# A change to a kernel

A Trainium2 kernel in raw Bass. Each change is traced through the code before it is run; then its result is given, and at the end why.

## The inputs

From the reference program:

~~~python
D_MODEL = 1024
BATCH = 1
SEQ = 512
DEPTH = 2
CTX_LEN = 256
GRID_W = 64
Q_BLOCK = 128
ROPE_THETA = 10000.0
EPS = 1e-6
F_GROUPS = 4
F_GROUP_DIM = 128
F_WIDTH = F_GROUPS * F_GROUP_DIM
MLA_HEADS = 8
MLA_Q_RANK = 256
MLA_KV_RANK = 256
MLA_NOPE_DIM = 64
MLA_ROPE_DIM = 32
MLA_QK_DIM = MLA_NOPE_DIM + MLA_ROPE_DIM
MLA_V_DIM = 64
MLA_WIDTH = MLA_HEADS * MLA_V_DIM
GQA_HEADS = 8
GQA_KV_HEADS = 2
GQA_GROUP = GQA_HEADS // GQA_KV_HEADS
GQA_HEAD_DIM = 64
GQA_WIDTH = GQA_HEADS * GQA_HEAD_DIM
GQA_KV_WIDTH = GQA_KV_HEADS * GQA_HEAD_DIM
N_BRANCHES = 3
D_FF = 4 * D_MODEL
N_MOD = 6
KV_COLS = MLA_KV_RANK + MLA_ROPE_DIM + 2 * GQA_KV_WIDTH
KV_SPLITS = (MLA_KV_RANK, MLA_KV_RANK + MLA_ROPE_DIM, MLA_KV_RANK + MLA_ROPE_DIM + GQA_KV_WIDTH)
REST_SPLITS = (F_WIDTH, F_WIDTH + MLA_Q_RANK, F_WIDTH + MLA_Q_RANK + GQA_WIDTH)
IN_COLS = KV_COLS + F_WIDTH + MLA_Q_RANK + GQA_WIDTH + N_BRANCHES * D_MODEL
HEAD_DIM = 64
N_A_LAYERS = DEPTH // 2
MEM_HEADS = 4
def setup_inputs(seed=0):
    out = dict(first_inputs(seed))
    for name, value in second_inputs(seed + 1).items():
        if name != "x":
            out[name + "_2"] = value
    return out
def setup_inputs(seed=0):
    import zlib
    import numpy as np
    out = dict(_drawn_inputs(seed))
    spreads = {}
    factors = {'ctx': 7.273,
     'b_ada': 4.072,
     'b_gate': 8.0,
     'mla_q_g': 8.0,
     'mla_kv_g': 8.0,
     'w_uq': 6.29,
     'w_uk': 6.879,
     'gqa_q_g': 8.0,
     'gqa_k_g': 8.0,
     'a_norm_2': 3.991,
     'a_q_norm_2': 8.0,
     'a_k_norm_2': 7.757,
     'a_lambda_q1_2': 3.689,
     'a_subln_2': 7.095,
     'kv_norm_2': 8.0,
     'b_norm_2': 8.0,
     'mem_norm_2': 8.0,
     'mem_q_norm_2': 8.0,
     'mem_k_norm_2': 8.0}
    for name, (base, spread) in spreads.items():
        noise = np.random.default_rng([zlib.crc32(name.encode()), seed]).standard_normal(out[name].shape)
        drawn = base * np.exp(spread * noise) if base else spread * noise
        out[name] = __import__('jax').numpy.asarray(drawn.astype(out[name].dtype))
    for name, factor in factors.items():
        out[name] = (out[name] * factor).astype(out[name].dtype)
    return out
~~~

## The kernel

This version passes the check below. Parts that the changes do not touch are left out, as marked.

~~~python
from collections import namedtuple
from contextlib import ExitStack, contextmanager
import itertools
from math import sqrt
import numpy as np
import concourse.bass as bass
from concourse import mybir
F32 = mybir.dt.float32
F32R = mybir.dt.float32r
I32 = mybir.dt.int32
ALU = mybir.AluOpType
ACT = mybir.ActivationFunctionType
AX_X = mybir.AxisListType.X
ds = bass.ds
P = 128
D = 1024
KD = D // P
S, M = 512, 256
T = S + M
XT, CT, NT = S // P, M // P, T // P
DEPTH = 2
EPS = 1e-6
H = 8
NOPE, ROT, QK = 64, 32, 96
HD = 64
KVH = 2
# ... lines 27 to 30 left out
GATE_COL = QG_COL + 512
# ... lines 32 to 35 left out
HEADS = 2 * H
SLOTS = 2
SLOT = 36 * P
# ... lines 39 to 42 left out
MEM_H = 4
# ... lines 44 to 52 left out
        self.sem, self.n = sem, 0
class Chain:
    def __init__(self, sem):
        self.sem, self.base, self.k = sem, 0, 0
# ... lines 57 to 73 left out
def bc(ap, axis, n):
    v = ap.unsqueeze(axis)
    shape = list(v.shape)
    shape[axis] = n
    return v.to_broadcast(shape)
def build(nc, A, out):
    ctx = ExitStack()
    with ctx:
        def sb(name, *shape, dt=F32):
            return ctx.enter_context(nc.sbuf_tensor(name, [P, *shape], dt))
        places = {}
# ... lines 85 to 87 left out
        def rounded_view(name, within, at, *shape):
            return nc.alloc_sbuf_tensor_at(name, [P, *shape], F32R, offset=places[within] + 4 * at)
        def signal(name):
            return Signal(ctx.enter_context(nc.semaphore(name)))
# ... lines 92 to 96 left out
        X = placed("X", NT, D)
        HT = placed("HT", KD, T)
        ring = [placed(f"ring{s}", SLOT) for s in range(SLOTS)]
        U = placed("U", 34128)
        ident = sb("ident", P)
        rope = sb("rope", XT, 96)
        modc = sb("modc", DEPTH, 6 * KD, 2)
        bgate = sb("bgate", 2, 3 * KD)
        gcol = sb("gcol", 4)
        grow = sb("grow", 2, HD)
        stat = sb("stat", 448)
        cst = sb("cst", 4)
        pick = sb("pick", 2, 2)
        def view(at, *shape):
            n = int(np.prod(shape))
            v = U[:, at:at + n]
            if len(shape) == 2:
                return v.rearrange("p (a b) -> p a b", b=shape[1])
            if len(shape) == 3:
                return v.rearrange("p (a b c) -> p a b c", b=shape[1], c=shape[2])
            return v
        P1 = view(0, NT, GATE_COL)
        O = view(0, NT, D)
        MIX = view(0, KD, T)
        at_ot = NT * GATE_COL
        OT = view(at_ot, KD, T)
# ... lines 123 to 129 stand in the diff
        G_ROWS = view(at_ft + 2 * D, 2, D)
        at_xn = at_ft + 4 * D
        XN = view(at_xn, D)
        XN_SPARE = view(at_ft, D)
        ps = ctx.enter_context(nc.psum_tensor("ps", [P, 8, 512], F32))
        x_d = nc.dram_tensor("x_scratch", (P, XT, D), F32).ap()
        hi_d = nc.dram_tensor("hi_scratch", (P, KD, T), F32).ap()
        mod_d = nc.dram_tensor("mod_scratch", (DEPTH, 2, 6 * D), F32).ap()
        LO = [rounded_view(f"w_lo{s}", f"ring{s}", 0, SLOT) for s in range(SLOTS)]
        HT_LO = rounded_view("ht_lo", "HT", 0, KD, T)
        ring_full = [signal(f"ring_full{s}") for s in range(SLOTS)]
        mm_done = signal("mm_done")
        evac_done = signal("evac_done")
# ... lines 143 to 158 left out
        hi_stored = signal("hi_stored")
# ... lines 160 to 199 left out
        o_taken = signal("o_taken")
        ones_ready = signal("ones_ready")
# ... lines 202 to 207 stand in the diff
        mac_loaded = [signal(f"mac_loaded{i}") for i in range(2)]
        mac_freed = signal("mac_freed")
# ... lines 210 to 216 left out
        credited = [mm_done, evac_done, act_done, dve_done, xn_ready, scores_ready, o_done]
        dve_chain = Chain(ctx.enter_context(nc.semaphore("dve_chain")))
        act_chain = Chain(ctx.enter_context(nc.semaphore("act_chain")))
        streams = []
        def stream(n, parts, issue):
# ... lines 222 to 224 left out
        def slot(s, k, n, at=0):
            return ring[s][:, at:at + k * n].rearrange("p (k n) -> p k n", n=n)
        def columns(w, k, width, base=0):
            def issue(sp, s, load):
                return [sp.dma_start(slot(s, k, width), rows(w, k)[:, :, ds(load * width + base, width)])]
            return issue
        def parts(hi_l, lo_l, hi_r, lo_r):
            return [(hi_l, hi_r), (hi_l, lo_r), (lo_l, hi_r)]
# ... lines 233 to 235 left out
                def _(act):
                    for k in range(KD):
                        act.activation(hi[:, k, 0:n], src[:, k, 0:n], ACT.Copy).then_inc(act_done.sem, 1)
                @b.vector
                def _(dve):
                    for k in range(KD):
                        dve.wait_ge(act_done.sem, act_done.n + k + 1)
                        last = dve.tensor_tensor(lo[:, k, 0:n], src[:, k, 0:n], hi[:, k, 0:n].bitcast(F32), ALU.subtract)
                    dve_chain.link(dve, last)
# ... lines 245 to 249 left out
        at_stream = [0]
        def first_loads(sp, wait):
            if at_stream[0] < len(streams):
                _, _, issue = streams[at_stream[0]]
                for s in range(SLOTS):
                    wait(s)
                    for d in issue(sp, s, s):
                        d.then_inc(ring_full[s].sem, 16)
        def gemm(G, mms, evac, depth, split=None, join=True, ready=None, loads=None, macs=None, behind=None, between=None, pieced=None, given=False, beside=None, middle=None):
            n, parts, issue = streams[at_stream[0]]
            at_stream[0] += 1
            with block(join) as b:
                @b.sync
                def _(sp):
                    for i in range(n // 2 - 1):
                        for s in range(SLOTS):
                            if macs:
                                macs.sp(sp, i * 2 + s)
                            sp.wait_ge(mm_done.sem, i * (2 * G) + mm_done.n + (s + 1) * G)
                            for d in issue(sp, s, i * 2 + s + 2):
                                d.then_inc(ring_full[s].sem, 16)
                    def free(s, then=None):
# ... lines 272 to 275 left out
                        sp.wait_ge(mm_done.sem, mm_done.n + (n - 1 + s) * G)
# ... lines 277 to 281 left out
                def _(pe):
                    def body(i):
                        for s in range(SLOTS):
                            pe.wait_ge(ring_full[s].sem, i * (16 * parts) + ring_full[s].n + 16 * parts)
                            for g in range(G):
# ... lines 287 to 307 left out
                                last.then_inc(mm_done.sem, 1)
                    loop(n, body)
                evac(b, n)
                if split:
                    name, cols, hi, pieces, *more = split
                    scale = more[0] if more else (None, None)
                    cols = cols if isinstance(cols, tuple) else (cols, cols)
                    def splitter(eng):
                        def body(i):
                            for s in range(SLOTS):
# ... lines 318 to 321 left out
                                one = cst[:, 1:2].to_broadcast([P, cols[s] // pieces])
# ... lines 323 to 377 left out
                    sp.dma_start(rope[:, :, :], A["rope"].rearrange("(t p) c -> p t c", p=P)).then_inc(loaded.sem, 16)
                @b.scalar
                def _(act):
                    cc = stat[:, 0:16].rearrange("p (k c) -> p k c", c=2)
                    with nc.allow_non_contiguous_dma("columns of the conditionings"):
                        act.dma_start(cc[:, :, 0:1], A["c"].rearrange("a (k p) -> p k a", p=P)).then_inc(c_loaded.sem, 16)
                        act.dma_start(cc[:, :, 1:2], A["c_ctx"].rearrange("(k p a) -> p k a", p=P, a=1)).then_inc(c_loaded.sem, 16)
                    act.wait_ge(c_loaded.sem, 32)
                    act.activation(stat[:, 16:32], stat[:, 0:16], ACT.Silu).then_inc(sil_ready.sem, 1)
                @b.gpsimd
                def _(pool):
                    for sg in credited:
                        pool.sem_inc(sg.sem, CREDIT)
                @b.vector
                def _(dve):
                    dve.memset(cst[:, 0:1], EPS)
                    dve.memset(cst[:, 1:2], 1.0)
                    for i in range(2):
                        for j in range(2):
                            dve.memset(pick[:, i, j:j + 1], 1.0 if i == j else 0.0)
# ... lines 398 to 403 left out
                def _(pe):
                    pe.wait_ge(bias_loaded.sem, 48)
                    for l in range(DEPTH):
                        last = pe.transpose(ps[:, 7, l * 6 * KD:(l + 1) * 6 * KD], BIAS[0:6 * KD, l, :],
                                            ident[0:6 * KD, 0:6 * KD])
                    last.then_inc(bias_turned.sem, 1)
                @b.vector
                def _(dve):
                    dve.wait_ge(bias_turned.sem, 1)
                    turned = ps[:, 7, 0:DEPTH * 6 * KD].rearrange("p (l j) -> p l j", l=DEPTH)
                    for c in range(2):
                        for part in range(6):
                            js = slice(part * KD, (part + 1) * KD)
                            last = dve.tensor_scalar(modc[:, :, js, c], turned[:, :, js], float(part % 3 == 1), None, ALU.add)
                    dve_chain.link(dve, last)
# ... lines 419 to 439 left out
                def _(dve):
                    dve.wait_ge(mod_turned.sem, 1)
                    m = modc[:, 0, 0:2 * KD, :]
                    dve.tensor_tensor(m, m, ps[:, 7, 0:4 * KD].rearrange("p (a b) -> p a b", b=2),
                                      ALU.add).then_inc(mod_ready.sem, 1)
# ... lines 445 to 447 left out
        class Macs:
            done = 0
# ... lines 450 to 493 left out
            def pieces(self, dve, slot_index, q0, q1):
# ... lines 495 to 547 left out
                def _(sp):
                    with nc.allow_non_contiguous_dma("columns of small parameters"):
                        for part in range(2):
                            sp.dma_start(bgate[:, part, :], A["b_gate"][l].rearrange("(j p) -> p j", p=P)).then_inc(loaded.sem, 16)
                        sp.dma_start(gcol[:, 0:2], A["mla_kv_g"][l].rearrange("(j p) -> p j", p=P)).then_inc(loaded.sem, 16)
                        sp.dma_start(gcol[:, 2:4], A["mla_q_g"][l].rearrange("(j p) -> p j", p=P)).then_inc(loaded.sem, 16)
                    sp.dma_start(grow[:, 0, :], A["gqa_q_g"][l].partition_broadcast(P)).then_inc(loaded.sem, 16)
                    sp.dma_start(grow[:, 1, :], A["gqa_k_g"][l].partition_broadcast(P)).then_inc(loaded.sem, 16)
                    sp.wait_ge(loaded.sem, loaded.n + 96)
# ... lines 557 to 615 left out
        def place_tile(act, p, l, part, t, bank, n=KD):
            who = 0 if t < XT else 1
            tokens = slice(t * P, (t + 1) * P)
# ... lines 619 to 624 left out
        def round_tile(act, p, t, n=None):
            tokens = slice(t * P, (t + 1) * P)
            act.wait_ge(turn_taken.sem, p.taken + (t if n is None else n) + 1)
            act.activation(HT_HI[:, :, tokens], HT[:, :, tokens], ACT.Copy).then_inc(hi_ready.sem, 1)
        def place_in_halves(act, p, l, part, t, bank):
            who = 0 if t < XT else 1
            tokens = slice(t * P, (t + 1) * P)
# ... lines 632 to 645 left out
        def rest_in_halves(dve, p, l, t):
            tokens = slice(t * P, (t + 1) * P)
            for half in range(2):
# ... lines 649 to 654 left out
                rest = dve.tensor_tensor(HT_LO[:, ks, tokens], HT[:, ks, tokens], HT_HI[:, ks, tokens].bitcast(F32),
                                         ALU.subtract)
                rest.then_inc((ht_ready if half else late_lo).sem, 1)
        def gain_tile(act, p, n, t, bank):
            tokens = slice(t * P, (t + 1) * P)
# ... lines 660 to 664 left out
        def rest_tile(pool, p, t, n=None):
            tokens = slice(t * P, (t + 1) * P)
# ... lines 667 to 676 left out
        def first_ht():
            p = tile_pass(NT, NT)
            ada_biases()
            with block(False) as b:
                @b.vector
                def _(dve):
                    for t in range(NT):
                        if t == 0:
                            dve.wait_ge(x_loaded.sem, 16)
                        if t == XT:
                            dve.wait_ge(ctx_loaded.sem, 16)
                        spread(dve, p, t, EPS, t)
                        dve.tensor_scalar(XNS[:, t, :], X[:, t, :], MV[:, t, 0:1], RSTD[:, t:t + 1],
                                          ALU.subtract, ALU.mult).then_inc(xn_ready.sem, 1)
                @b.scalar
                def _(act):
# ... lines 693 to 696 left out
                    for t in range(NT):
# ... lines 698 to 700 left out
                        if t == 4:
                            act.wait_ge(ring_full[0].sem, 16)
# ... lines 703 to 707 left out
                def _(pool):
                    for q in range(4):
                        pool.wait_ge(w_rounded[0].sem, q + 1)
                        pool.tensor_tensor(LO[0][:, first_piece(q)], ring[0][:, first_piece(q)],
                                           PROJECT_W[0][:, first_piece(q)].bitcast(F32), ALU.subtract).then_inc(w_split[0].sem, 1)
# ... lines 713 to 716 left out
                def _(sp):
                    store_hi(sp, p)
                @b.scalar
                def _(act):
                    act.wait_ge(mod_ready.sem, 1)
                    for t in range(NT):
                        place_tile(act, p, 0, 0, t, 2 * (t % 2), HALF)
                        act.wait_ge(half_placed.sem, t + 1)
                        round_tile(act, p, t)
                @b.gpsimd
                def _(pool):
                    for t in range(NT):
                        rest_tile(pool, p, t)
# ... lines 730 to 732 left out
        def place_half(dve, p, t):
            who = 0 if t < XT else 1
            tokens = slice(t * P, (t + 1) * P)
# ... lines 736 to 749 left out
        def project(nt, width, col, dst, join=True, ready=None, macs=None, given=False, beside=None, more=False):
            def mms(s, g, d):
                tokens = slice(g * P, (g + 1) * P)
                return [(4 + d, width, [p for k in range(KD) for p in parts(HT_HI[:, k, tokens], HT_LO[:, k, tokens],
                                                                           *weight_parts(s, PROJECT_W, width, k, 0, width))])]
            def evac(b, n):
                @b.scalar
                def _(act):
                    def body(i):
                        for s in range(2):
                            for g in range(nt):
                                d = s * nt + g
                                act.wait_ge(mm_done.sem, i * (2 * nt) + mm_done.n + d + 1)
                                act.activation(dst[:, g, ds(i * (2 * width) + col + s * width, width)],
                                               ps[:, 4 + d % 4, 0:width], ACT.Copy).then_inc(evac_done.sem, 1)
                    loop(n, body)
# ... lines 766 to 779 left out
        def fourier(nt):
            groups = [(0, XT, S, 1, f) for f in range(4)] + [(XT, CT, M, S // M, f) for f in range(4) if nt > XT]
# ... lines 782 to 787 left out
            with block(False) as b:
                @b.tensor
                def _(pe):
                    def sums(i):
                        t0, n, toks, step, f = groups[i]
                        for trig in range(2):
# ... lines 794 to 800 left out
                            last.then_inc(mm_done.sem, 1)
                    def transform(i):
                        toks = groups[i][2]
# ... lines 804 to 807 left out
                        last.then_inc(mm_done.sem, 1)
                    pe.wait_ge(dft_loaded.sem, dft_loaded.n)
                    pe.wait_ge(evac_done.sem, evac_done.n)
                    for i in range(N + 1):
                        if i < N:
                            sums(i)
# ... lines 814 to 819 stand in the diff
                        t0, n, toks, step, f = groups[i]
                        half = toks // 2
                        for trig in range(2):
                            src, to = ps[:, 2 * (i % 2) + trig], AB[i % 2][:, trig]
                            act.wait_ge(mm_done.sem, mm_done.n + sums_at(i, trig))
# ... lines 825 to 827 left out
                    def transform(i):
                        t0, n, toks, step, f = groups[i]
                        act.wait_ge(mm_done.sem, mm_done.n + transform_at(i))
# ... lines 831 to 843 left out
                            transform(i - 1)
            act_done.n += 1
# ... lines 846 to 851 stand in the diff
        def squares(dve, src, sums, width):
            shape = list(src.shape)[1:]
# ... lines 854 to 859 left out
        def turn(dve, src, first, second, cos, sin, tmps, done=None):
# ... lines 861 to 867 left out
            if done:
                last.then_inc(done.sem, 1)
            else:
                dve_chain.link(dve, last)
        def tmp4(*shape, places=None):
# ... lines 873 to 882 left out
        def grouped(nt, nq):
            return (P1[:, 0:nt, KG_COL:VG_COL].rearrange("p t (h d) -> p t h d", d=HD),
                    P1[:, 0:nq, QG_COL:GATE_COL].rearrange("p t (h d) -> p t h d", d=HD),
                    RS[:, 12:12 + 2 * nt].rearrange("p (a b) -> p a b", b=2),
                    RS[:, 24:24 + 8 * nq].rearrange("p (a b) -> p a b", b=8))
        def prepare_vector(b, nt, nq):
            kg, qg, kg_sums, qg_sums = grouped(nt, nq)
# ... lines 890 to 893 left out
            def _(dve):
# ... lines 895 to 901 left out
                dve.tensor_tensor(cq, cq, bc(RS[:, 6:6 + nq], 2, 256), ALU.mult).then_inc(latents_scaled.sem, 1)
                dve.tensor_tensor(ckv, ckv, bc(RS[:, 0:nt], 2, 256), ALU.mult).then_inc(latents_scaled.sem, 1)
                kr = P1[:, 0:XT, KR_COL:KR_COL + ROT]
                turn(dve, kr, kr[:, :, 0:16], kr[:, :, 16:32], rope[:, :, 0:16], rope[:, :, 16:32], tmp4(XT, 16), kr_turned)
        def grouped_heads(dve, nt, nq):
            kg, qg, kg_sums, qg_sums = grouped(nt, nq)
            spare = X[:, :, :].rearrange("p t d -> p (t d)")
            places = [spare[:, at:at + S] for at in (0, S, 4 * T, 4 * T + S)]
            dve.tensor_tensor(kg, kg, bc(kg_sums, 3, HD), ALU.mult)
            dve_chain.link(dve, dve.tensor_tensor(qg, qg, bc(qg_sums, 3, HD), ALU.mult))
# ... lines 912 to 924 stand in the diff
                jobs.append(([P1[:, t, col:col + P] for t in range(n)], j, n * P))
            with block(False) as b:
                @b.tensor
                def _(pe):
                    for n, (srcs, _, _) in enumerate(jobs):
                        pe.wait_ge(latents_scaled.sem, latents_scaled.n + 1 + n // 2)
                        pe.wait_ge(evac_done.sem, evac_done.n + n - 3)
                        for i, src in enumerate(srcs):
                            last = pe.transpose(ps[:, LATENT_BANKS[n] + i // 4, (i % 4) * P:(i % 4 + 1) * P], src, ident[:, :])
# ... lines 934 to 944 stand in the diff
        LATENT_BANKS = (6, 0, 2, 4)
        at_kf = at_att
# ... lines 947 to 974 stand in the diff
                    for g, (pairs, cols, dst, gain) in enumerate(groups):
                        act.wait_ge(mm_done.sem, mm_done.n + g + 1)
                        if g == 2 * nq:
                            act.wait_ge(kr_turned.sem, kr_turned.n)
                        src = ps[:, g % 8, 0:cols]
# ... lines 980 to 984 left out
                def _(sp):
                    sp.wait_ge(mm_done.sem, mm_done.n + len(groups))
                    for d in streams[at_stream[0]][2](sp, 0, 0):
# ... lines 988 to 1001 stand in the diff
                        dve.wait_ge(evac_done.sem, evac_done.n + 2 * t + 4)
                        two = qm[:, t:t + 2]
                        turn(dve, two, two[:, :, :, 64:80], two[:, :, :, 80:96], bc(rope[:, t:t + 2, 0:16], 2, H),
                             bc(rope[:, t:t + 2, 16:32], 2, H),
                             [view(at_pr + i * 256, 2, H, 16) for i in range(4)], q_turned if t == XT - 2 else None)
                @b.gpsimd
                def _(pool):
                    kr = P1[:, 0:nt, KR_COL:KR_COL + ROT]
                    pool.wait_ge(kr_turned.sem, kr_turned.n)
                    for h in range(H):
                        last = pool.tensor_copy(KF[:, 0:nt, h, NOPE:QK], kr)
                    last.then_inc(ones_ready.sem, 1)
# ... lines 1014 to 1020 stand in the diff
        PART = KD * 96
        homes = [("X", 0), ("X", 4 * T), ("U", at_ft + 4 * T)]
        QH, QL, KH, KL = [[rounded_view(f"{name}{i}", where, at + n * T, T) for i, (where, at) in enumerate(homes)]
                          for n, name in enumerate(("q_hi", "q_lo", "k_hi", "k_lo"))]
        VA = [rounded_view(f"v_hi{p}", "ring1", 1536 + p * 1536, NT, P) for p in range(2)]
        VB = [rounded_view(f"v_lo{p}", "ring1", 1536 + p * 1536 + 768, NT, P) for p in range(2)]
        PB = 4
        PH = [rounded_view(f"p_hi{i}", "U", at_pr + i * 512, 512) for i in range(PB)]
        PF = [ring[1][:, i * 512:(i + 1) * 512] for i in range(PB - 1)] + [view(at_pr + PB * 512, 512)]
        PL = [rounded_view(f"p_lo{i}", "ring1", i * 512, 512) for i in range(PB - 1)] + [
            rounded_view(f"p_lo{PB - 1}", "U", at_pr + PB * 512, 512)]
# ... lines 1032 to 1037 left out
        def ones_row(dve, i):
            dve.tensor_scalar(KH[i][QK:QK + 1, :], cst[QK:QK + 1, 1:2].to_broadcast([1, T]), 1.0, None, ALU.mult)
# ... lines 1040 to 1044 left out
        def attend(l, nq):
# ... lines 1046 to 1056 left out
            pieces = {h: (["q", "k", "rest"] if new_keys(h) else ["q", "rest"] if ctx else ["q"]) for h in range(HEADS)}
# ... lines 1058 to 1091 left out
                return g % UH in (1, 4, UH - 1)
            def early(*kinds):
                return [t[2:] for t in times if t[0] < 0 and t[2] in kinds]
# ... lines 1095 to 1101 stand in the diff
                @b.sync
                def _(sp):
                    for h in range(HEADS):
                        past(sp, n_taken, nt_0, h + 1)
                        sp.dma_start(row(h)[:, 0:nq * P].rearrange("a (t q) -> a t q", q=P).bitcast(F32),
                                     NMT[0:nq, :].bitcast(F32)).then_inc(row_loaded.sem, 16)
                        if H < h <= H + 4:
                            past(sp, pv_done, pv_0, H * UH)
                            hi_again(sp, 2 * (h - H - 1))
                @b.tensor
# ... lines 1112 to 1117 stand in the diff
                                src = q_cols(h, t) if what == "q" else k_cols(h, t)
                                c = at + t % XT * P
                                last = pe.transpose(ps[0:QK if mla(h) else HD, 4, c:c + P], src, ident[:, :])
                        last.then_inc(j_ready.sem, 1)
                    def maximum(h, m):
# ... lines 1123 to 1127 left out
                        q, k = QH[h % HB], KH[kbuf(h)]
# ... lines 1129 to 1161 left out
                    def values(g):
# ... lines 1163 to 1169 left out
                        va, vb, hi, lo = VA[h % 2], VB[h % 2], PH[g % PB], PL[g % PB]
# ... lines 1171 to 1175 left out
                                last = pe.matmul(o, lhsT[:, t, :], rhs[:, c], start=(n == 0 and t in (0, XT) and t == (XT if j == 6 else 0)),
                                                 stop=(n == 2 and t == NT - 1))
# ... lines 1178 to 1188 stand in the diff
                        for kind, h, i in due(g, "piece", "row"):
                            piece(h, i) if kind == "piece" else maxima_turned(h)
# ... lines 1191 to 1204 left out
                def _(act):
# ... lines 1206 to 1228 left out
                    def inverse_sums(h, part):
                        r = h % 2 * HD
                        ones = slice(HD - r, P - r)
# ... lines 1232 to 1246 left out
                    for g in range(LAST + 1):
                        exponentials(g + AHEAD)
                        if g == LAST:
                            act.wait_ge(ring_full[0].sem, ring_full[0].n + 16 * 6)
                            act.wait_ge(v_split.sem, vs_0 + values_at[HEADS])
                            for q in range(2):
                                cols = slice(q * 4 * P, (q + 1) * 4 * P)
                                act.activation(gate_w[:, cols], ring[0][:, cols], ACT.Copy).then_inc(w_rounded[0].sem, 1)
# ... lines 1255 to 1257 left out
                def _(dve):
# ... lines 1259 to 1293 left out
                    def output(h, part):
                        r = h % 2 * HD
                        v, ones = slice(r, r + HD), slice(HD - r, P - r)
# ... lines 1297 to 1317 left out
                    for g in range(LAST + 1):
                        for t in due(g, "rest", "maximum", "row", "output"):
                            work(*t)
# ... lines 1321 to 1326 stand in the diff
                    def rest(g):
                        if g >= LAST:
# ... lines 1329 to 1333 left out
                        pool.tensor_tensor(PL[g % PB][:, :], PF[g % PB], PH[g % PB][:, :].bitcast(F32),
                                           ALU.subtract).then_inc(p_split.sem, 1)
                    def head_values(h, part):
# ... lines 1337 to 1340 left out
                        cols = slice(0, HD) if p == 0 else slice(HD, P)
# ... lines 1342 to 1346 left out
                        else:
                            pool.wait_ge(v_rounded.sem, vr_0 + n + 1)
                            pool.tensor_tensor(VB[p][:, :, cols], src, VA[p][:, :, cols].bitcast(F32),
                                               ALU.subtract).then_inc(v_split.sem, 1)
# ... lines 1351 to 1371 left out
            for sg in (v_rounded, v_split):
                sg.n += values_at[HEADS]
# ... lines 1374 to 1379 stand in the diff
        SIG = view(at_att + KD * T, 512), view(at_att + KD * T + 512, 256)
        at_y = KD * T + 24 * P
        Y_W = [[[rounded_view(f"y_w_hi{s}{i}_{at}", "U", at, n * P) for at, n in places] for i, places in enumerate(of)]
               for s, of in enumerate((([(at_y, 4)], [(at_y + 4 * P, 4)]),
                                       ([(at_y + 8 * P, 4)], [(at_y + 12 * P, 1), (33728, 3)])))]
        GATE_HT = rounded_view("gate_ht_hi", "U", at_att, KD, T)
# ... lines 1386 to 1395 left out
        def gates_issue(l):
            def issue(sp, s, load):
# ... lines 1398 to 1404 left out
        def gated(l, nq, macs):
# ... lines 1406 to 1418 left out
            def parts_of(s, br, what):
                cols = columns_of(br, what)
# ... lines 1421 to 1452 left out
            def evac(b, n):
                @b.scalar
                def _(act):
                    def weights(u, which):
                        act.wait_ge(ring_full[u].sem, ring_full[u].n + 16 * 6)
# ... lines 1458 to 1468 left out
                    for u in range(n):
                        for g, (br, (c0, c1)) in enumerate(order(u)):
                            act.wait_ge(mm_done.sem, mm_done.n + u * G + g + 1)
# ... lines 1472 to 1477 left out
                def _(pool):
                    one = cst[:, 1:2].to_broadcast([P, 4 * P])
                    for u in range(n):
                        s = u % 2
                        pool.wait_ge(ring_full[s].sem, ring_full[s].n + (u // 2 + 1) * 16 * 6)
# ... lines 1483 to 1559 left out
        def mix_norm(l, nq, G, macs):
# ... lines 1561 to 1569 left out
            with block(False) as b:
# ... lines 1571 to 1628 left out
                def _(act):
                    act.wait_ge(mixed.sem, mixed_now)
                    def first_weights():
                        act.wait_ge(ring_full[1].sem, ring_full[1].n + 16)
                        for q in range(W_PIECES // 2):
                            two = slice(q * 2 * WN // W_PIECES, (q + 1) * 2 * WN // W_PIECES)
# ... lines 1635 to 1687 left out
        WN = KD * CH * P
        W_PIECES = 8
# ... lines 1690 to 1768 left out
                    def _(sp):
                        sp.dma_start(x_d, X[:, 0:XT, :]).then_inc(x_stored.sem, 16)
# ... lines 1771 to 2101 left out
        def project2(tiles, width, src, dst, w_hi=None, join=True, ready=None, bank=0, behind=None, beside=None,
                     gain=None, by=("vector", "vector"), between=None, given=False):
# ... lines 2104 to 2128 left out
        def features(tiles, src, dst, func, w_hi, by="vector", beside=None, hi=None, lo=None, scale=1.0, join=True, gain=None,
                     ready=None, behind=None, bank=0, between=None, middle=None, loads=None):
# ... lines 2131 to 2147 left out
                    def _(pool):
                        for g in range(2 * tiles):
                            pool.wait_ge(evac_done.sem, evac_done.n + g + 1)
                            pool.tensor_tensor(lo[:, g, :], dst[:, g, :], hi[g][:, :].bitcast(F32), ALU.subtract)
# ... lines 2152 to 2199 left out
        def heads(x, n=None):
# ... lines 2201 to 2265 left out
                    def _(act):
                        self.round(act, 1)
                    @b.tensor
                    def _(pe):
                        self.first(pe, which)
                        banks_read(pe)
                        pe.wait_ge(w_split[1].sem, self.split[1] + KD)
                        for t in range(XT):
                            for k in self.order:
                                self.products(pe, 1, t, k)
                            if entry and t >= 2:
                                entry.turn(pe, t - 2)
# ... lines 2278 to 2303 left out
            def turn(self, pe, t):
                turn_tile(pe, self.p, t, self.source(t), self.bank(t))
# ... lines 2306 to 2401 left out
        class Sticks:
# ... lines 2403 to 2406 left out
            UP, PAIRS = 3, SB_H // 2
# ... lines 2408 to 2475 left out
            def run(self, out, gates):
                UP, PAIRS, LAST = self.UP, self.PAIRS, self.LAST
# ... lines 2478 to 2599 left out
        def softmaxes(l, qm, front, norms=None, sticks=None):
# ... lines 2601 to 2603 left out
            C = len(jobs)
# ... lines 2605 to 2770 left out
            with block(False) as b:
# ... lines 2772 to 2930 left out
                def _(dve):
# ... lines 2932 to 2996 left out
                    def value_ones():
                        for p in range(2):
                            ones = slice(HD, P) if p == 0 else slice(0, HD)
                            one = bc(cst[:, 1:2].to_broadcast([P, CT]), 2, HD)
# ... lines 3001 to 3227 left out
                def _(pool):
                    entry.scaled(pool, 0)
                    for q in range(1, 4):
                        entry.scaled(pool, q)
                        entry.weights_rest(pool, q - 1)
                    entry.rest(pool, 0)
                    entry.weights_rest(pool, 3)
                    for t in range(1, XT):
                        entry.rest(pool, t)
# ... lines 3237 to 3239 left out
                def _(act):
                    entry.place(act, XT + 1)
                @b.gpsimd
                def _(pool):
                    for t in range(XT, NT):
                        entry.rest(pool, t)
        def memory_and_queries(split_b, entry):
            def mms(s, g, d):
# ... lines 3248 to 3252 left out
                tokens = slice(g * P, (g + 1) * P)
# ... lines 3254 to 3256 left out
            def evac(b, n):
                @b.scalar
                def _(act):
                    for s in range(2):
                        for g in range(4):
                            act.wait_ge(mm_done.sem, mm_done.n + s * 4 + g + 1)
                            dst = QM2[:, g, :] if s else MK[1][:, g % 2, g // 2 * 256:g // 2 * 256 + 256]
                            act.activation(dst, ps[:, g, 0:256], ACT.Copy).then_inc(evac_done.sem, 1)
# ... lines 3265 to 3273 left out
        def gates_ahead(tiles, src, dst, w_hi, between, middle, beside, loads):
            with block(False) as b:
                @b.scalar
                def _(act):
                    act.wait_ge(ring_full[0].sem, ring_full[0].n + 16)
                    for q in range(4):
                        piece = slice(q * tiles * 2 * P, (q + 1) * tiles * 2 * P)
                        act.activation(w_hi[0][:, piece], ring[0][:, piece], ACT.Copy).then_inc(w_rounded[0].sem, 1)
# ... lines 3282 to 3304 left out
        for l in range(DEPTH):
# ... lines 3306 to 3317 left out
                early.first = -1
            fourier_loads(now)
# ... lines 3320 to 3327 stand in the diff
            mix, wo_done_at = mix_norm(l, nq, G, macs)
            now = mlp(l, nq, mix, wo_done_at)
        second_block()
def constants():
# ... lines 3332 to 3338 left out
    rope = np.concatenate([*angles(ROT), *angles(HD)], -1).astype(np.float32)
# ... lines 3340 to 3369 left out
~~~

## The check

Each version is built for the chip and then run in the instruction-level simulator with its race detector on. The run must end, and the outputs must be finite and agree with the reference within bounds. A version can fail by a data race, a semaphore race, a deadlock, NaN or inf, wrong values, a read of memory that it has not written, or a refusal by the build. The simulator fills memory that was never written with NaN and refuses most reads of bytes that still belong to an earlier tile.

## Change 1, to the kernel above

~~~diff
--- before.py
+++ after.py
@@ -123,7 +123,11 @@
         DFT = X[:, 0:XT, :].rearrange("p t (a n) -> p (t a) n", n=S)
         at_ft = at_ot + KD * T
         FT = view(at_ft, 4, T)
-        CTT = view(at_ft + 4 * T, 4, T)
+        CTT_HI = rounded_view("ctt_hi", "U", at_ot, 4, T)
+        CTT_LO = rounded_view("ctt_lo", "U", at_ft + 4 * T, 4, T)
+        at_uv = 30144 + 768 + 1024
+        UQ_HI, UK_HI = [rounded_view(n, "U", at_ot + 4 * T + at, 2, w) for n, at, w in (("uq_hi", 0, 768), ("uk_hi", 1536, 512))]
+        UV_HI = rounded_view("uv_hi", "U", at_uv, 2, 512)
         at_att = at_ft + 8 * T
         ATT = 30144 - at_att
         GB_ROWS = view(at_ft, 2, D)
@@ -202,6 +206,10 @@
         q_turned = signal("q_turned")
         latents_scaled = signal("latents_scaled")
         kr_turned = signal("kr_turned")
+        up_rounded = signal("up_rounded")
+        up_split = signal("up_split")
+        latents_split = signal("latents_split")
+        heads_turned = signal("heads_turned")
         r_ready = signal("r_ready")
         w1_free = signal("w1_free")
         p_cast = signal("p_cast")
@@ -814,6 +822,23 @@
                         if i:
                             transform(i - 1)
                 prepare_vector(b, NT, nt)
+                @b.gpsimd
+                def _(pool):
+                    one = cst[:, 1:2].to_broadcast([P, 512])
+                    pool.wait_ge(mm_done.sem, mm_done.n)
+                    pool.wait_ge(hi_stored.sem, hi_stored.n)
+                    _, parts, _ = streams[at_stream[0]]
+                    done = 0
+                    for slot_index, at, hi in ((0, 0, UQ_HI), (0, 1536, UK_HI), (1, 0, UV_HI)):
+                        pool.wait_ge(ring_full[slot_index].sem, ring_full[slot_index].n + 16 * parts)
+                        flat = hi[:, :, :].rearrange("p k n -> p (k n)")
+                        for q in range(0, flat.shape[1], 512):
+                            w = ring[slot_index][:, at + q:at + q + 512]
+                            pool.tensor_tensor(flat[:, q:q + 512], w, one, ALU.mult).then_inc(up_rounded.sem, 1)
+                            done += 1
+                            pool.wait_ge(up_rounded.sem, up_rounded.n + done)
+                            pool.tensor_tensor(LO[slot_index][:, at + q:at + q + 512], w, flat[:, q:q + 512].bitcast(F32),
+                                               ALU.subtract).then_inc(up_split.sem, 1)
                 @b.scalar
                 def _(act):
                     def sums(i):
@@ -846,6 +871,7 @@
             dve_done.n += 1
             mm_done.n += 3 * N
             evac_done.n += 3 * N
+            up_rounded.n += 7
             return mm_done.n - 3 * N + sums_at(N - 1, 1)
         RS = stat[:, 128:128 + 96]
         TMP = view(at_att, 6144)
@@ -912,13 +938,17 @@
             for n, heads, src, g in ((nt, KVH, kg, 1), (nq, H, qg, 0)):
                 gains = bc(bc(grow[:, g, :], 1, heads), 1, n)
                 dve_chain.link(dve, dve.tensor_tensor(src, src, gains, ALU.mult))
-            for heads, src in ((KVH, kg), (H, qg)):
-                for t in range(0, XT, 2):
-                    two = src[:, t:t + 2]
-                    turn(dve, src, two[:, :, :, 0:32], two[:, :, :, 32:64],
-                         bc(rope[:, t:t + 2, 32:64], 2, heads), bc(rope[:, t:t + 2, 64:96], 2, heads),
-                         tmp4(2, heads, 32, places=places))
-        def latents(nt, nq):
+            for t in range(0, XT, 2):
+                turn_heads(dve, kg, KVH, t, places)
+        def turn_heads(dve, src, heads, t, places, done=None):
+            two = src[:, t:t + 2]
+            turn(dve, src, two[:, :, :, 0:32], two[:, :, :, 32:64],
+                 bc(rope[:, t:t + 2, 32:64], 2, heads), bc(rope[:, t:t + 2, 64:96], 2, heads),
+                 tmp4(2, heads, 32, places=places), done)
+        def turn_queries(dve, nt, nq, t):
+            spare = [view(at_ot + 4096 + i * S, S) for i in range(4)]
+            turn_heads(dve, grouped(nt, nq)[1], H, t, spare, heads_turned)
+        def latents(nt, nq, sums_done):
             jobs = []
             for j in (2, 3, 0, 1):
                 n, col = (nt, j * P) if j < 2 else (nq, CQ_COL + (j - 2) * P)
@@ -934,11 +964,28 @@
                         last.then_inc(mm_done.sem, 1)
                 @b.scalar
                 def _(act):
+                    act.wait_ge(hi_stored.sem, hi_stored.n)
                     for n, (_, j, cols) in enumerate(jobs):
                         act.wait_ge(mm_done.sem, mm_done.n + n + 1)
                         src = ps[:, LATENT_BANKS[n]:LATENT_BANKS[n] + 2, :].rearrange("p a b -> p (a b)")[:, 0:cols]
-                        act.activation(CTT[:, j, 0:cols], src, ACT.Identity,
+                        act.activation(CTT_HI[:, j, 0:cols], src, ACT.Identity,
                                        scale=gcol[:, j:j + 1]).then_inc(evac_done.sem, 1)
+                @b.vector
+                def _(dve):
+                    dve.wait_ge(mm_done.sem, sums_done)
+                    for i in range(HB - 1):
+                        ones_row(dve, i)
+                    for p in range(2):
+                        ones = slice(HD, P) if p == 0 else slice(0, HD)
+                        one = bc(cst[:, 1:2].to_broadcast([P, NT]), 2, HD)
+                        dve.tensor_scalar(VA[p][:, :, ones], one, 1.0, None, ALU.mult)
+                        dve.tensor_scalar(VB[p][:, :, ones], one, 0.0, None, ALU.mult)
+                    for n, (_, j, cols) in enumerate(jobs):
+                        dve.wait_ge(evac_done.sem, evac_done.n + n + 1)
+                        src = ps[:, LATENT_BANKS[n]:LATENT_BANKS[n] + 2, :].rearrange("p a b -> p (a b)")[:, 0:cols]
+                        dve.scalar_tensor_tensor(CTT_LO[:, j, 0:cols], src, gcol[:, j:j + 1],
+                                                 CTT_HI[:, j, 0:cols].bitcast(F32), ALU.mult,
+                                                 ALU.subtract).then_inc(latents_split.sem, 1)
             latents_scaled.n += 2
             mm_done.n += len(jobs)
             evac_done.n += len(jobs)
@@ -947,28 +994,35 @@
         KF = view(at_kf, NT, H * QK).rearrange("p t (h d) -> p t h d", d=QK)
         VF = view(at_kf + NT * H * QK, NT, 512)
         at_pr = at_kf + NT * (H * QK + 512)
-        def up(nt, nq, sums_done):
-            n, parts, issue = streams[at_stream[0]]
+        def up(nt, nq):
+            _, pieces, _ = streams[at_stream[0]]
             at_stream[0] += 1
-            uq, uk = slot(0, 2, 768), slot(0, 2, 512, 1536)
+            UQ_LO = LO[0][:, 0:1536].rearrange("p (k n) -> p k n", n=768)
+            UK_LO = LO[0][:, 1536:2560].rearrange("p (k n) -> p k n", n=512)
             groups = []
             for t in range(nq):
                 for h in range(2):
-                    groups.append(([(CTT[:, 2 + k, t * P:(t + 1) * P], uq[:, k, h * 384:(h + 1) * 384]) for k in range(2)],
+                    cols, tokens = slice(h * 384, (h + 1) * 384), slice(t * P, (t + 1) * P)
+                    groups.append(([pair for k in range(2) for pair in parts(CTT_HI[:, 2 + k, tokens], CTT_LO[:, 2 + k, tokens],
+                                                                            UQ_HI[:, k, cols], UQ_LO[:, k, cols])],
                                    384, P1[:, t, F_COL + h * 384:F_COL + (h + 1) * 384], QK ** -0.5))
             for t in range(nt):
-                groups.append(([(CTT[:, k, t * P:(t + 1) * P], uk[:, k, :]) for k in range(2)], 512,
+                tokens = slice(t * P, (t + 1) * P)
+                groups.append(([pair for k in range(2) for pair in parts(CTT_HI[:, k, tokens], CTT_LO[:, k, tokens],
+                                                                        UK_HI[:, k, :], UK_LO[:, k, :])], 512,
                                KF[:, t, :, 0:NOPE], None))
             with block(False) as b:
                 @b.tensor
                 def _(pe):
-                    for s in range(2):
-                        pe.wait_ge(ring_full[s].sem, ring_full[s].n + 16 * parts)
-                    pe.wait_ge(hi_stored.sem, hi_stored.n)
                     for g, (pairs, cols, _, _) in enumerate(groups):
-                        pe.wait_ge(evac_done.sem, evac_done.n + max(g - 7, min(0, g // 2 - 2)))
+                        if g in (0, 2, 4):
+                            pe.wait_ge(latents_split.sem, latents_split.n + 2 + g // 2)
+                        if g in (0, 2 * nq):
+                            pe.wait_ge(up_split.sem, up_split.n + (5 if g else 3))
+                        if g >= 8:
+                            pe.wait_ge(evac_done.sem, evac_done.n + g - 7)
                         for k, (lhsT, rhs) in enumerate(pairs):
-                            last = pe.matmul(ps[:, g % 8, 0:cols], lhsT, rhs, start=(k == 0), stop=(k == 1))
+                            last = pe.matmul(ps[:, g % 8, 0:cols], lhsT, rhs, start=(k == 0), stop=(k == len(pairs) - 1))
                         last.then_inc(mm_done.sem, 1)
                 @b.scalar
                 def _(act):
@@ -988,14 +1042,6 @@
                         d.then_inc(ring_full[0].sem, 16)
                 @b.vector
                 def _(dve):
-                    dve.wait_ge(mm_done.sem, sums_done)
-                    for i in range(HB - 1):
-                        ones_row(dve, i)
-                    for p in range(2):
-                        ones = slice(HD, P) if p == 0 else slice(0, HD)
-                        one = bc(cst[:, 1:2].to_broadcast([P, NT]), 2, HD)
-                        dve.tensor_scalar(VA[p][:, :, ones], one, 1.0, None, ALU.mult)
-                        dve.tensor_scalar(VB[p][:, :, ones], one, 0.0, None, ALU.mult)
                     grouped_heads(dve, nt, nq)
                     qm = P1[:, 0:nq, F_COL:F_COL + 768].rearrange("p t (h d) -> p t h d", d=QK)
                     for t in range(0, XT, 2):
@@ -1014,7 +1060,9 @@
             ones_ready.n += 1
             q_turned.n += 1
             for s in range(2):
-                ring_full[s].n += 16 * parts
+                ring_full[s].n += 16 * pieces
+            up_split.n += 7
+            latents_split.n += 4
             mm_done.n += len(groups)
             evac_done.n += len(groups)
         HB = 3
@@ -1095,7 +1143,8 @@
             casts = list(itertools.accumulate([0] + [int(on_dve(g)) for g in range(LAST)]))
             prologue = early("piece", "maximum", "row")
             v_mm, v_evac = mm_done.n, evac_done.n
-            uv = slot(1, 2, 512)
+            UV_LO = LO[1][:, 0:1024].rearrange("p (k n) -> p k n", n=512)
+            turned_at = {1: 0, 4: 2}
             def value_tile(n):
                 return n - 1 if 0 <= n - 1 < NT else None
             with block(False) as b:
@@ -1112,6 +1161,8 @@
                 def _(pe):
                     def piece(h, i):
                         n = piece_at[h] + i
+                        if h == H and i == 0:
+                            pe.wait_ge(heads_turned.sem, heads_turned.n + len(turned_at))
                         past(pe, j_split, js_0, n)
                         for what, tiles, at in piece_parts(h, i):
                             for t in tiles:
@@ -1178,11 +1229,14 @@
                         last.then_inc(pv_done.sem, 1)
                     def up_values(t):
                         past(pe, evac_done, v_evac, t - 2)
-                        for k in range(2):
-                            last = pe.matmul(ps[:, 5 + t % 3, :], CTT[:, k, t * P:(t + 1) * P], uv[:, k, :], start=(k == 0),
-                                             stop=(k == 1))
+                        tokens = slice(t * P, (t + 1) * P)
+                        pairs = [pair for k in range(2) for pair in parts(CTT_HI[:, k, tokens], CTT_LO[:, k, tokens],
+                                                                          UV_HI[:, k, :], UV_LO[:, k, :])]
+                        for k, (lhsT, rhs) in enumerate(pairs):
+                            last = pe.matmul(ps[:, 5 + t % 3, :], lhsT, rhs, start=(k == 0), stop=(k == len(pairs) - 1))
                         last.then_inc(mm_done.sem, 1)
                     pe.wait_ge(evac_done.sem, v_evac)
+                    pe.wait_ge(up_split.sem, up_split.n)
                     pe.wait_ge(q_turned.sem, q_turned.n)
                     pe.wait_ge(ones_ready.sem, ones_ready.n)
                     def turns(g):
@@ -1321,6 +1375,8 @@
                         rounded(g + AHEAD - 1)
                         for t in due(g, "late rest"):
                             work(*t)
+                        if g in turned_at:
+                            turn_queries(dve, NT, nq, turned_at[g])
                     dve.wait_ge(o_taken.sem, o_0 + HEADS)
                 @b.gpsimd
                 def _(pool):
@@ -1374,6 +1430,7 @@
             for sg in (mm_done, evac_done):
                 sg.n += NT
             r_ready.n += HEADS * (1 + ctx)
+            heads_turned.n += len(turned_at)
             hi_back.n += 64
         OT_HI = rounded_view("ot_hi", "X", 0, KD, T)
         OT_LO = rounded_view("ot_lo", "U", at_ot, KD, T)
@@ -3320,8 +3377,8 @@
             project(nq, REST // 4, KV_COLS, P1, False, macs=early)
             sums_done = fourier(nq)
             kr_turned.n += 1
-            latents(NT, nq)
-            up(NT, nq, sums_done)
+            latents(NT, nq, sums_done)
+            up(NT, nq)
             attend(l, nq)
             macs = Macs([(l, part, half) for part in (2, 3, 4, 5) for half in range(2)], 1 if last else 2, 7)
             G = gated(l, nq, macs)
~~~

### Trace

1. The hunks in order.
- Views: `CTT` gives way to `CTT_HI` (U, at_ot), `CTT_LO` (the old place), `UQ_HI`, `UK_HI`, `UV_HI`.
- Signals: `up_rounded`, `up_split`, `latents_split`, `heads_turned`.
- `fourier`: a gpsimd stream splits ring weights; `up_rounded.n += 7`.
- `grouped_heads`: only keys are turned; `turn_heads` and `turn_queries` are new.
- `latents`: act waits `hi_stored`; DVE gains the ones rows, V ones and `CTT_LO`.
- `up`: six products per group, new PE waits, banks 0-7; the ones code leaves.
- `up` tail: `up_split.n += 7`, `latents_split.n += 4`.
- `attend`: split value products (banks 5-7), a PE wait on `up_split`, query turns at g = 1 and 4, a wait before head 8.
- Callers: `sums_done` goes to `latents`.

2. Addresses in words. GATE_COL = 544 + 512 + 256 + 512 = 1824, so at_ot = 10944, at_ft = 17088, at_att = 23232. `CTT_HI` is 10944-14016, `UQ_HI` 14016-15552, `UK_HI` 15552-16576, `CTT_LO` 20160-23232, `UV_HI` 31936-32960. at_pr = 23232 + 4608 + 3072 = 30912, so `UV_HI` starts at at_pr + 1024 and ends at at_pr + 2048. The views are disjoint from each other and lie inside U (34128). They alias existing storage, so there is no space growth.

3. Weight split on GpSimd. Are the counts right? UQ is 1536/512 = 3 pieces, UK 2, UV 2: seven. Slot 0 offset 0 is UQ and 1536 is UK; these agree with the old `slot(0, 2, 768)` and `slot(0, 2, 512, 1536)`. Before each piece stands `ring_full[slot_index].n + 16 * parts`, the same total PE used to wait for. The first op writes `flat` from `w`; then `pool.wait_ge(up_rounded.sem, up_rounded.n + done)` waits for 1, 2, ... 7. The Trainium skill's GPSIMD page says consecutive Pool instructions are no barrier between cores. Here the wait stands between producer and consumer, and the subtract's in-place write to `LO` follows a completed read of `w`. All operands are SBUF, legal for this engine. `parts` is local to that function, so the helper `parts` used in `up` stays intact. Closed.

4. Who owned 14016-16576 before? The placement of `HT_HI` is left out. The pool waits `mm_done.n`, the end of project's products, and `hi_stored.n`, the store. If `HT_HI` stands at at_ot, both its PE reads and its DMA read are ordered before the new writes. Act likewise waits `hi_stored` in `latents` before `CTT_HI`. The counter `hi_stored.n` does not change in the visible end of `fourier`. Other tenants of 31936-32960 (mac buffers) stand in unprinted lines, so no finding can rest on them.

5. `CTT_HI` and `CTT_LO`. Jobs run j = 2, 3, 0, 1 in banks 6-7, 0-1, 2-3, 4-5. Act reads a pair after `mm_done.n + n + 1` and signals `evac_done`; DVE waits `evac_done.n + n + 1`, then reads the same pair. Could act and DVE meet in one bank? Act has by then moved to the next job's pair, so no collision. `scalar_tensor_tensor` takes one PSUM tensor, a [P,1] SBUF scalar and one SBUF tensor, within the one-PSUM-input limit of the Trainium skill's PSUM page. Both outputs are F32R views, so each is rounded by its writer.
The old CTT writes by act at 20160 came after the same `mm_done` values; DVE follows act, so PE readers of earlier contents stay ordered.

6. Does PE in `up` overwrite banks DVE still reads? g = 0 waits `latents_split` 2: jobs 0 and 1, which free banks 6, 7, 0, 1 and complete CTT rows 2 and 3. g = 2 waits 3 and frees banks 2, 3; g = 4 waits 4 and frees banks 4, 5; g = 6, 7 use banks already free. With nq = 4, g = 8 returns to bank 0 and waits `evac_done.n + 1`, group 0's evacuation; with nq = 6 and nt = 6 the last, g = 17, waits +10, group 9 in bank 1. Keys begin at g = 2*nq, after all four latents. Weights: 3 at g = 0 covers UQ, 5 at 2*nq covers UK. Closed.

7. Removed waits. PE no longer waits `ring_full`: the pool does, and PE waits on the pool. `hi_stored` reaches PE through act, `evac_done`, DVE and `latents_split`. The refill of ring[0] waits for all `up` products, which follow all five slot-0 splits. Closed.

8. The moved ones code. `sums_done` is the absolute value returned by `fourier`, and DVE waits for it first. `ones_row` for i = 0, 1 writes X homes (KH at 1536-2304 and 4608-5376); the spare places of `grouped_heads` are 0-1024 and 3072-4096, disjoint. Home 2, over `CTT_LO`, is not among them (`HB - 1` = 2). V ones are ring1 from 1536, above UV's 0-1024. Can DVE deadlock waiting for `evac_done`? PE's latents need `latents_scaled`, produced by DVE earlier in `prepare_vector`; no cycle.

9. `up_values` in attend. PE waits `up_split.n`, which after `+= 7` includes both UV pieces. `UV_HI` coincides with PH[2] and PH[3]. Can rounding overwrite it early? The old `uv` lay under PF[0] and PF[1], which act fills first; PH[2] is made from PF[2], later. The order of scores against value tiles stands in left-out lines. The q-turn temporaries end at 31936, exactly where `UV_HI` begins. OT chunks 0-3 cover `CTT_HI`: head 0's output follows its `values`, which follow all six tiles. Home 2 over `CTT_LO` rows 0 and 1 has the same read window as the old CTT. No conflict shows.

10. Query turns. At g = 1 tiles 0-1, at g = 4 tiles 2-3: all four rotary tiles. The temporaries are 15040-17088, four of 512 words, and each product is 2*8*32 = 512. They cover dead `UQ_HI`/`UK_HI` tails, whose PE readers in `up` precede the attend work on which DVE already depended. OT chunks there belong to heads 10 and later. Gains on `qg` were chained before. Two increments meet `heads_turned.n + 2` at piece (8, 0).
Does that piece come before DVE reaches g = 4? Heads 0-4 precede it at UH units each; since g % UH is tested against 4 and UH - 1, UH is well above AHEAD-scale distances, so no cycle. The first turn ends without a chain link; the second turn rewrites the same temporaries three units later on the same engine, with several cross-engine waits between them. That is a write after a read, and no failure shows.

11. Layer 1 repeats with counters advanced: `up_rounded` 7, `up_split` 7, `latents_split` 4, `heads_turned` 2, all matching the increments issued. Arithmetic: three of four split products, the pattern of the other gemms, so accuracy holds.

12. Weighing: no printed line gives a certain failure. The riskiest new access is the pool's writing of `UQ_HI`, `UK_HI` and `UV_HI` during `fourier`, ordered by `mm_done.n` and `hi_stored.n`; an unseen reader on another engine would make it a data race. The other risk is `UV_HI` under PH[2], which rests on the left-out order of scores against value tiles. The forecast is a pass, with a data race as the alternative.

Verdict before the run: it passes the check (chance of passing: 77 in 100).

### Result

The version passed the check. It also gave the right result on a Trainium2 chip.

## Why change 1 passed

A near version failed with a data race:

~~~text
RaceCondition: Single-core race (core 0)
WRITE(uq_hi_51) without proper synchronization with prior op READ(ht_hi_57) which is PE instruction #856, but this WRITE is only synchronized with PE instructions through #842.
Prior Instruction I-1612 :  PE Matmult out=[dt.float32@ps_set+3072:[[4096, 128], [1, 320]]] in=[dt.float32r@w_lo1_55_set+1280:[[4608, 128], [1, 320]], dt.float32r@ht_hi_57_set+3072:[[6144, 128], [1, 128]]] start_tensor_calc=False stop_tensor_calc=False tile_size=(128, 128) tile_position=(0, 0) 
[cut]
~~~

From that version to this one:

~~~diff
--- before.py
+++ after.py
@@ -826,4 +826,5 @@
                 def _(pool):
                     one = cst[:, 1:2].to_broadcast([P, 512])
+                    pool.wait_ge(mm_done.sem, mm_done.n)
                     pool.wait_ge(hi_stored.sem, hi_stored.n)
                     _, parts, _ = streams[at_stream[0]]
~~~

The easiest place to break is GpSimd's early write of `UQ_HI`. `UQ_HI` starts at word 14016 of U, over storage that project's matmuls read as `HT_HI`. The protecting line is `pool.wait_ge(mm_done.sem, mm_done.n)`, which holds the stream until all project products are complete.

The near version lacked only that line, and its message names the pair: the write of `uq_hi_51` against the read of `ht_hi_57` by PE #856. The operand offset 3072 is k = 4 of 768 columns; the weight is `w_lo1`, the output bank 6. This fits slot 1, g = 0: d = 6, bank 4 + 6 % 4 = 6, and the 14th product of that group.

Without the line, the pool waited on `hi_stored` and on `ring_full[0]`. The reload of slot 0 needs only slot 0's last products, so likely #842 is their last: 856 - 14 = 842. Slot 1's products still read `HT_HI` then.

The deciding rule comes from the code's shared addresses and the message: a DMA that waits for one slot's products does not order a write against the other slot's later reads. The near version on a chip: not run.

The trace in hindsight. The forecast was right. Step 4 decided it: it joined the pool's writes at 14016-16576 to project's reads and store and named both waits; step 12 ranked that access first. 

Step 4 left the placement of `HT_HI` conditional, because its line is left out; the message confirms the overlap, and its offset 3072 fits a start at 10944, since 10944 + 3072 = 14016. Step 9 rested on left-out score order, and step 10 on a guess about the size of UH. The pass shows no race or deadlock reported there, and the right result was seen on the chip.

To carry over. When weight preparation is moved ahead onto another engine and writes over an operand buffer, check that its wait covers the last matmul of both ring slots, since a filled ring slot shows only that the matmuls up to this slot's last earlier reader are done.
